# A change to a kernel

A Trainium2 kernel in raw Bass. Each change is traced through the code before it is run; then its result is given, and at the end why.

## The inputs

From the reference program:

~~~python
D_MODEL = 1024
BATCH = 1
SEQ = 512
DEPTH = 2
N_MEM = 256
GRID_W = 64
EPS = 1e-6
FOURIER_GROUPS = 4
FOURIER_GROUP_DIM = D_MODEL // 8
FOURIER_WIDTH = FOURIER_GROUPS * FOURIER_GROUP_DIM
NA_HEADS = 4
NA_HEAD_DIM = D_MODEL // 8
NA_WIDTH = NA_HEADS * NA_HEAD_DIM
NA_KH = 8
NA_KW = 16
AB_IN_WIDTH = FOURIER_WIDTH + 3 * NA_WIDTH
AB_OUT_WIDTH = FOURIER_WIDTH + NA_WIDTH
CONV_WIDTH = 3
XA_HEADS = 4
XA_HEAD_DIM = D_MODEL // XA_HEADS
D_FF = 2 * D_MODEL
N_EVEN = (DEPTH + 1) // 2
N_ODD = DEPTH // 2
DEPTH_2 = 1
RET_HEADS = 8
RET_DK = 64
RET_DV = 128
DN_HEADS = 8
DN_DK = 128
DN_DV = 128
CHUNK = 128
SHORT_CONV = 4
FFN_CONV = 3
D_FF_2 = 2816
ROPE_BASE = 10000.0
GN_EPS = 1e-5
RET_QK = RET_HEADS * RET_DK
RET_V = RET_HEADS * RET_DV
DN_QK = DN_HEADS * DN_DK
DN_V = DN_HEADS * DN_DV
SPLITS = (RET_QK, RET_QK, RET_V, RET_V, DN_QK, DN_QK, DN_V, DN_V, DN_HEADS, DN_HEADS, D_MODEL, D_MODEL)
D_IN = sum(SPLITS)
DN_CONV_CH = 2 * DN_QK + DN_V
def setup_inputs(seed=0):
    out = dict(first_inputs(seed))
    for name, value in second_inputs(seed + 1).items():
        if name != "x":
            out[name + "_2"] = value
    return out
def setup_inputs(seed=0):
    import zlib
    import numpy as np
    out = dict(_drawn_inputs(seed))
    spreads = {}
    factors = {'rpb': 8.0,
     'ffn_conv_b': 2.687,
     'ret_norm_g_2': 3.455,
     'dn_norm_g_2': 3.848,
     'ffn_conv_b_2': 8.0}
    for name, (base, spread) in spreads.items():
        noise = np.random.default_rng([zlib.crc32(name.encode()), seed]).standard_normal(out[name].shape)
        drawn = base * np.exp(spread * noise) if base else spread * noise
        out[name] = __import__('jax').numpy.asarray(drawn.astype(out[name].dtype))
    for name, factor in factors.items():
        out[name] = (out[name] * factor).astype(out[name].dtype)
    return out
~~~

## The kernel

This version passes the check below. Parts that the changes do not touch are left out, as marked.

~~~python
from contextlib import ExitStack
import concourse.bass as bass
import numpy as np
from concourse import mybir
F32 = mybir.dt.float32
F32R = mybir.dt.float32r
ACT = mybir.ActivationFunctionType
ALU = mybir.AluOpType
AX = mybir.AxisListType
P = 128
D = 1024
KT = D // P
T = 512
# ... lines 14 to 18 left out
RING = 5
LEAD = RING - 1
KB = 1024
NA_H = 4
# ... lines 23 to 32 stand in the diff
FF2 = 2816
DN_H = 8
NCH = T // P
BIG_SLOTS = 2 * FF2 // P
TAIL = 34 * KB
PARAM_COLS = {}
# ... lines 39 to 54 left out
N_PARAMS = sum(c for _, c in PARAM_COLS.values())
HEAD_COLS = PARAM_COLS["xa0"][0]
# ... lines 57 to 62 stand in the diff
        def sb(name, shape, dt=F32):
            return ctx.enter_context(nc.sbuf_tensor(name, shape, dt))
        def sem(name):
            return ctx.enter_context(nc.semaphore(name))
        H = sb("H", [P, KT, T])
        XH = sb("XH", [P, KT, T], F32R)
        XL = sb("XL", [P, KT, T], F32R)
# ... lines 70 to 73 left out
        R = sb("R", [P, T])
# ... lines 75 to 77 left out
        ACC = sb("ACC", [P, T])
        SQ = sb("SQ", [P, T])
# ... lines 80 to 82 left out
        sm = sb("sm", [P, 128])
        a0 = nc.sbuf_base + (w_hi_at - nc.sbuf_base) % 512
        arena = sb("arena", [P, (BIG_SLOTS * T * 4 + TAIL) // 4])
        ps = ctx.enter_context(nc.psum_tensor("ps", [P, 8, T], F32))
        def at(name, kb, shape, dt=F32):
# ... lines 88 to 95 stand in the diff
            return ap.rearrange("p (u two) -> p two u", two=2)
        def pcol(name, i=0, n=1):
            c = PARAM_COLS[name][0] + i
            return par[:, c:c + n]
        HID = at("HID", 0, [P, BIG_SLOTS, T], F32R)
# ... lines 101 to 106 stand in the diff
        ZC = at("ZC", SCR + 24, [P, NA_H, 4 * P])
        FE = at("FE", SCR + 32, [P, NA_H, 5, P])
# ... lines 109 to 119 stand in the diff
        ML = at("ML", TL + 16, [P, KT, NMEM], F32R)
        MH = at("MH", TL + 26, [P, KT, NMEM], F32R)
        QX = at("QX", SCR, [P, KT, T])
        PX = at("PX", SCR + 16, [P, 2, NCH, NMEM])
        PTX = at("PTX", SCR + 24, [P, 2, 2, T])
        MSQ = at("MSQ", SCR, [P, KT, NMEM])
        MACC = at("MACC", SCR + 8, [P, NMEM])
# ... lines 127 to 141 left out
        RV = at("RV", SCR + 16, [P, NCH, RET_H * P])
# ... lines 143 to 179 left out
        TC = at("TC", 79.5, [P, 4, NCH, DN_H])
# ... lines 181 to 216 left out
        first, count = {}, {}
# ... lines 218 to 234 left out
        x_loaded = [sem(f"x_loaded{i}") for i in range(KT // 2)]
        c_loaded = sem("c_loaded")
        g_loaded = sem("g_loaded")
        x0_loaded = sem("x0_loaded")
        w0_loaded = sem("w0_loaded")
        w0_hi, w0_lo = sem("w0_hi"), sem("w0_lo")
        warm_zero = sem("warm_zero")
# ... lines 242 to 247 stand in the diff
        x_hi = sem("x_hi")
        x_lo = sem("x_lo")
        acc_done = sem("acc_done")
        st_done = sem("st_done")
        ln_done = sem("ln_done")
        r_done = sem("r_done")
# ... lines 254 to 259 stand in the diff
        na_s, na_add, na_mn, na_exp, na_rr, na_p, na_t, na_pt, na_pv = [
            sem(f"na_{x}") for x in ("s", "add", "mn", "exp", "rr", "p", "t", "pt", "pv")]
        y0_hi, y0_lo = sem("y0_hi"), sem("y0_lo")
        b2_sel = sem("b2_sel")
        m_sq, m_acc, m_st, m_ln, m_r, m_hi, m_done = [
            sem(f"m_{x}") for x in ("sq", "acc", "st", "ln", "r", "hi", "done")]
# ... lines 266 to 312 left out
        rows_dram = nc.dram_tensor("rows_dram", (2, DN_H, T), F32, kind="Internal").ap()
        h_dram = nc.dram_tensor("h_dram", (P, KT * T), F32, kind="Internal").ap()
        def gain_of(name, c):
            return sm[:, 100 + c:101 + c] if name is None else pcol(name, c)
# ... lines 317 to 320 left out
        def _(sp):
            def load(mat, k, c_of, slot, freed):
                for s, v in freed:
                    sp.wait_ge(s, v)
                view = mat.rearrange("(k p) n -> p k n", p=P)
                at_col = 0
                for c, width in c_of:
                    sp.dma_start(w_raw[:, slot, :, at_col:at_col + width],
# ... lines 329 to 335 stand in the diff
            for name, mat, nk, groups in phases:
                u0, per = first[name], nk // 2
                if name == "rqk":
                    sp.wait_ge(h_upd, KT * (rp_index["wo1"] + 1))
                    for tab, src in ((COS, "rot_cos"), (SIN, "rot_sin"), (AGE, "age")):
                        sp.dma_start(tab[:, :], ins[src]).then_inc(t_loaded, 16)
                if name == "dab":
                    u = u0
                    sp.wait_ge(w_used, u - RING + 1)
                    view = mat.rearrange("(k p) n -> p k n", p=P)
                    dst = w_raw[:, u % RING, :, :].rearrange("p a (b c) -> p (a b) c", c=P)
# ... lines 347 to 354 left out
                if name == "rv":
                    sp.wait_ge(bn_dve, 4 + KT)
                    sp.dma_start(h_dram, H[:, :, :].rearrange("p k t -> p (k t)")).then_inc(h_saved, 16)
                for g in range(len(groups)):
                    if name == "wo2" and g == 1:
                        sp.wait_ge(dn_dve, 4)
                        sp.wait_ge(h_saved, 16)
                        sp.dma_start(H[:, :, :].rearrange("p k t -> p (k t)"), h_dram).then_inc(h_back, 16)
                    for k in range(per):
# ... lines 364 to 367 left out
                        if name == "out0" and (g, k) == (0, per - 1):
                            sp.wait_ge(f1_done, NA_H)
# ... lines 370 to 387 stand in the diff
                sp.dma_start(ov[:, k, :], H[:, k, :]).then_inc(out_stored, 16)
            sp.wait_ge(out_stored, 16 * KT)
        @block.gpsimd
        def _(pool):
            nc.gpsimd.memset(eps_c[:, 0:1], EPS)
            nc.gpsimd.memset(eps_c[:, 1:2], GN_EPS).then_inc(pad_zero, 1)
            def lo(u):
                s = u % RING
                pool.wait_ge(hi_done, u)
                nc.gpsimd.tensor_tensor(w_lo[:, s, :, :], w_raw[:, s, :, :], w_hi[:, s, :, :].bitcast(F32),
                                        ALU.subtract).then_inc(lo_done, 1)
            for j in range(2):
                pool.wait_ge(w0_hi, j + 1)
                nc.gpsimd.tensor_tensor(w_lo[:, 0, j, :], w_raw[:, 0, j, :], w_hi[:, 0, j, :].bitcast(F32),
                                        ALU.subtract).then_inc(lo_done if j else w0_lo, 1)
# ... lines 403 to 426 stand in the diff
        def _(act):
            state = {"split": 0}
            def split(u):
                s = u % RING
                act.wait_ge(w_loaded[s], load_value[u])
                nc.scalar.activation(w_hi[:, s, :, :], w_raw[:, s, :, :], ACT.Copy).then_inc(hi_done, 1)
# ... lines 433 to 436 left out
            def norm_inputs(j, c, gain):
                nc.scalar.activation(ACC[:, :] if c == 0 else SQ[:, :], H[:, c, :], ACT.Square).then_inc(sq_done, 1)
                if gain is None:
                    if c >= 2:
                        act.wait_ge(acc2_done, c - 1)
                    nc.scalar.activation(ACC2[:, :] if c == 0 else SQ2[:, :], H[:, c, :], ACT.Square,
                                         scale=pcol("final1", c)).then_inc(sq2_done, 1)
# ... lines 444 to 455 left out
            def rms(name, columns=False):
# ... lines 457 to 461 left out
                if name in BY_TOKEN:
                    nc.scalar.activation(LNC[:, :], ps[:, bank + 1, 0:NCH], ACT.Ln, bias=eps_c[:, 0:1]).then_inc(lnc_done, 1)
                nc.scalar.activation(LNT[:, :], ps[:, bank, :], ACT.Ln, bias=eps_c[:, 0:1]).then_inc(ln_done, 1)
                act.wait_ge(ln_done, n + 1)
                nc.scalar.activation(R[:, :], LNT[:, :], ACT.Exp, scale=-0.5).then_inc(r_done, 1)
# ... lines 467 to 476 stand in the diff
            state["split"] = 1
            for c in range(KT):
                if c == 0:
# ... lines 480 to 486 stand in the diff
                elif c == 1:
                    act.wait_ge(w_loaded[0], 16)
# ... lines 489 to 495 stand in the diff
            rms("in0")
            split_to(first["in0"] + count["in0"] + LEAD)
# ... lines 498 to 532 stand in the diff
                u0 = first[f"kv{l}"]
                for g in range(4):
# ... lines 535 to 537 left out
                    if g < 2:
                        nc.scalar.activation(KX[:, 4 * g:4 * g + 4, :], ps[:, b:b + 4, 0:NMEM], ACT.Copy).then_inc(kv_out, 1)
                    else:
                        nc.scalar.activation(VX[:, :, (g - 2) * T:(g - 1) * T], ps[:, b:b + 2, :], ACT.Copy).then_inc(kv_out, 1)
            def cross(l):
                def xe(h):
# ... lines 544 to 547 left out
                    for t in range(NCH):
                        b = 2 * (h % 2) + t // 2
                        nc.scalar.activation(PX[:, h % 2, t, :], ps[:, b, (t % 2) * NMEM:(t % 2 + 1) * NMEM],
                                             ACT.Exp, bias=sm[:, 48 + 4 * (h % 2) + t:49 + 4 * (h % 2) + t],
                                             scale=SCALE_X,
                                             accum_out=sm[:, 56 + 4 * (h % 2) + t:57 + 4 * (h % 2) + t]
# ... lines 554 to 567 left out
            def ffn(l):
# ... lines 569 to 571 left out
                b0 = PARAM_COLS[f"ffn_b{l}"][0]
                for g in range(ng):
                    split_to(u0 + 4 * g + 4 + LEAD)
                    for q in range(2):
                        act.wait_ge(ffn_dve, g * FD + nd + 6 + q)
                        nc.scalar.activation(EG[:, q, :], CV[:, q, :], ACT.Gelu,
                                             bias=par[:, b0 + 2 * g + q:b0 + 2 * g + q + 1]).then_inc(ffn_act, 1)
# ... lines 579 to 611 left out
            def retention():
# ... lines 613 to 616 left out
                half = P // 4
# ... lines 618 to 635 left out
                for h in range(RET_H):
# ... lines 637 to 643 left out
                    nc.scalar.activation(RLN[:, :], ps[:, 3 * (h % 2) + 1, :], ACT.Ln, scale=float(D) / P,
                                         bias=eps_c[:, 1:2]).then_inc(ret_ln, 1)
# ... lines 646 to 789 left out
        def _(pe):
# ... lines 791 to 869 left out
            pe.wait_ge(in0_z, 3)
# ... lines 871 to 878 left out
            pe.wait_ge(in0_z, 7)
            for g in range(NA_H):
                pe.wait_ge(f1_out, g + 1)
                for i in range(4):
                    half = slice((i // 2) * (T // 2), (i // 2 + 1) * (T // 2))
# ... lines 884 to 917 stand in the diff
                if after is not None:
# ... lines 919 to 923 left out
            def kv(l):
                u0 = first[f"kv{l}"]
                rp = KT * (rp_index[f"out{l}"] + 1)
                pe.wait_ge(m_done, 2)
                for g in range(4):
                    if g < 2:
                        pe.wait_ge(h_upd, rp - 4 + 4 * g)
# ... lines 931 to 951 left out
            def cross(l):
# ... lines 953 to 974 left out
                def xv(h):
# ... lines 976 to 986 left out
            def ffn(l):
# ... lines 988 to 993 left out
                for g in range(2, ng):
                    pe.wait_ge(ffn_dve, nd + FD * (g - 2) + 8)
                    group(u0 + 4 * g, 4, 4 * (g % 2), XH, XL)
# ... lines 997 to 1000 left out
                      lambda kt: [(ffn_dve, nd + FD * (kt // 2 + 1))])
# ... lines 1002 to 1008 stand in the diff
                    for g in range(6):
                        if g == 0:
                            group(u0, 4, 0, XH, XL, x_ready("in1"), after=stats("in1"))
# ... lines 1012 to 1255 left out
        def _(dve):
            def over(ap, n):
                return ap.unsqueeze(1).broadcast_to([P, n, ap.shape[-1]])
# ... lines 1259 to 1263 left out
            def norm_inputs(j, c, gain):
# ... lines 1265 to 1274 left out
                nc.vector.scalar_tensor_tensor(out=XL[:, c, :], in0=H[:, c, :], scalar=gain_of(gain, c),
                                               in1=XH[:, c, :].bitcast(F32), op0=ALU.mult,
                                               op1=ALU.subtract).then_inc(x_lo, 1)
            def residual(name, flip=0):
                j = rp_index[name]
                by_row = name == "down2"
                for g in range(2):
                    if not (by_row and g):
                        dve.wait_ge(w_used, first[name] + count[name] // 2 * (g + 1))
                    for c in range(4 * g, 4 * g + 4):
                        if by_row and g:
                            dve.wait_ge(row_done, c - 3)
                        nc.vector.tensor_tensor(H[:, c, :], ps[:, (c + flip) % 8, :], H[:, c, :],
                                                ALU.add).then_inc(h_upd, 1)
                        if c > 4 * g:
                            norm_inputs(j + 1, c - 1, gain_after[name])
# ... lines 1291 to 1296 stand in the diff
                    dve.wait_ge(x0_loaded, 16)
# ... lines 1298 to 1304 stand in the diff
                    add_square(0, c)
            dve.wait_ge(c_loaded, 32)
            nc.vector.tensor_tensor(sm[:, 100:100 + KT], pcol("final1", 0, KT), pcol("mix2", 0, KT),
                                    ALU.mult).then_inc(g12_done, 1)
            def fold():
                half = T // 2
                dve.wait_ge(in0_z, 1)
                a, b = AB[:, 0, :, :], AB[:, 1, :, :]
                nc.vector.tensor_tensor(a, Z[:, :, 0:half], Z[:, :, half:T], ALU.add).then_inc(fold_done, 1)
                nc.vector.tensor_tensor(b, Z[:, :, 0:half], Z[:, :, half:T], ALU.subtract).then_inc(fold_done, 1)
                nc.vector.memset(FE[:, :, 1, 0:1], 0.0).then_inc(fold_done, 1)
                nc.vector.memset(FE[:, :, 4, 1:P], 0.0).then_inc(fold_done, 1)
                dve.wait_ge(fold_done, 2)
                for i, (x, op) in enumerate(((a, ALU.add), (a, ALU.subtract), (b, ALU.subtract), (b, ALU.add))):
                    nc.vector.tensor_tensor(FE[:, :, i, 1:P], x[:, :, 1:P], mirrored(x), op).then_inc(fold_done, 1)
                for i, x, t in ((0, a, 0), (2, b, 0), (3, b, P), (4, a, P)):
                    nc.vector.tensor_copy(FE[:, :, i, 0:1], x[:, :, t:t + 1]).then_inc(fold_done, 1)
            u0 = first["in0"]
            dve.wait_ge(r_done, 1)
            dve.wait_ge(rc_done, 1)
# ... lines 1325 to 1339 stand in the diff
            for g in range(NA_H):
# ... lines 1341 to 1374 stand in the diff
            dve.wait_ge(m_r, 1)
            for k in range(KT):
                mm = nc.vector.scalar_tensor_tensor(out=M[:, k, :], in0=M[:, k, :], scalar=pcol("mem", k),
# ... lines 1378 to 1380 left out
            nc.vector.tensor_tensor(ML[:, :, :], M[:, :, :], MH[:, :, :].bitcast(F32), ALU.subtract).then_inc(m_done, 1)
# ... lines 1382 to 1456 left out
            def conv_mixer():
# ... lines 1458 to 1462 left out
                for q in range(2):
# ... lines 1464 to 1488 left out
                    nc.vector.tensor_tensor(TY[:, :, :], bank(2), over(R[:, :], 4), ALU.mult).then_inc(cm_dve, 1)
                    dve.wait_ge(cm_dve, n + 16)
                    nc.vector.tensor_tensor(TY[:, :, :], TY[:, :, :], CVC[:, :, :], ALU.mult).then_inc(cm_dve, 1)
# ... lines 1492 to 1497 stand in the diff
                    conv_mixer()
# ... lines 1499 to 1505 left out
            def scaled(dst, b, done):
                nc.vector.tensor_tensor(dst, banks(b), over(R[:, :], 4), ALU.mult).then_inc(done, 1)
            def retention():
# ... lines 1509 to 1521 left out
                for g in range(2):
                    rotate(g, (RQ, RK)[g])
                    dve.wait_ge(w_used, first["rv"] + 4 * g + 4)
                    part = RV[:, :, g * T:(g + 1) * T]
# ... lines 1526 to 1768 left out
            def block2():
                between()
                retention()
                for g in range(2):
                    part = slice(4 * g, 4 * g + 4)
# ... lines 1774 to 1789 left out
                for g in range(2):
                    part = slice(4 * g, 4 * g + 4)
# ... lines 1792 to 1800 left out
                for g in range(2):
                    part = slice(4 * g, 4 * g + 4)
# ... lines 1803 to 1824 left out
def shape_constants():
    c = {}
    ident = np.eye(P)
    half = P // 4
    m = np.arange(P)
    causal = np.where(np.arange(P)[None, :] >= np.arange(P)[:, None], 0.0, -1e30)
    tiles = {"ident": ident, "ones": np.full((P, P), 1.0 / D), "causal": causal}
# ... lines 1832 to 1844 left out
    odd = 2 * np.pi * ((s[:, None] * (2 * u[None, :] + 1)) % T) / T
    seq = np.stack([np.cos(even), -np.sin(even), np.cos(odd), -np.sin(odd)], axis=1)
    sign = 1.0 - 2.0 * (u % 2)
    seq[0, 1], seq[0, 3] = sign, -sign
    c["fourier_seq"] = seq.astype(np.float32)
    g = np.arange(P)
# ... lines 1851 to 1856 stand in the diff
    f = {"mem": feat(a["mem_norm_g"]), "final1": feat(a["final_norm_g"]), "mix2": feat(a["g_mix_2"][0]),
# ... lines 1858 to 1860 left out
         "a_log": np.pad(a["dn_a_log_2"].T, ((0, P - DN_H), (0, 0))),
         "dt_bias": np.pad(a["dn_dt_bias_2"].T, ((0, P - DN_H), (0, 0)))}
    for l in range(2):
        f[f"mix{l}"] = feat(a["mix_norm_g"][l])
        f[f"xa{l}"] = feat(a["xa_norm_g"][l])
# ... lines 1866 to 1874 stand in the diff
    return {k: np.ascontiguousarray(v) for k, v in out.items()}
# ... lines 1876 to 1878 left out
LOG_GAMMA = [float(np.log(1.0 - 2.0 ** (-5.0 - h))) for h in range(RET_H)]
SCALE_NA = float(P) ** -0.5
SCALE_X = float(2 * P) ** -0.5
# ... lines 1882 to 1884 left out
def build(nc, arrays):
    ins = {n: nc.dram_tensor(n, a.shape, F32, kind="ExternalInput").ap() for n, a in arrays.items()}
# ... lines 1887 to 1896 left out
~~~

## The check

Each version is built for the chip and then run in the instruction-level simulator with its race detector on. The run must end, and the outputs must be finite and agree with the reference within bounds. A version can fail by a data race, a semaphore race, a deadlock, NaN or inf, wrong values, a read of memory that it has not written, or a refusal by the build. The simulator fills memory that was never written with NaN and refuses most reads of bytes that still belong to an earlier tile.

## Change 1, to the kernel above

~~~diff
--- before.py
+++ after.py
@@ -23,10 +23,9 @@
 GRID_W = 64
 ROWS = T // GRID_W
 NA_KH, NA_KW = 8, 16
+NA_Q = 16
 RPB_W = 2 * NA_KW - 1
-RPB_PAD = GRID_W - NA_KW
-RPB_PW = RPB_W + 2 * RPB_PAD
-NA_ROWS = 2 * NA_KH - 2
+RPB_SIDE = 8
 XA_H = 4
 FF1 = 2048
 RET_H = 8
@@ -57,6 +56,7 @@
 CONSTS = {"ident": 0, "ones": 1, "causal": 2}
 N_CONST = len(CONSTS)
 LEVELS = (1, 2, 4, 8, 16, 32, 64)
+NA_WIDE = (192, 256)
 def program(nc, ins, out):
     ctx = ExitStack()
     with ctx:
@@ -88,8 +88,18 @@
             return nc.alloc_sbuf_tensor_at(name, shape, dt, offset=a0 + int(kb * KB))
         ident = cst[:, CONSTS["ident"], :]
         ones = cst[:, CONSTS["ones"], :]
-        def backwards(ap):
-            return bass.AP(ap.tensor, ap.offset + P - 1, [list(ap.ap[0]), [P, T // P], [-1, P]])
+        def by_column(ap):
+            return bass.AP(ap.tensor, ap.offset + P - 1, [list(ap.ap[0]), [-1, ROWS], [P, NCH], [-ROWS, NA_Q]])
+        def reversed_half(ap, side):
+            return bass.AP(ap.tensor, ap.offset + P - 1 - 64 * side, [list(ap.ap[0]), [P, NCH], [-1, ROWS], [-ROWS, 8]])
+        def block_half(ap, side):
+            return ap.rearrange("p (t b r c) -> p t b r c", t=NCH, b=2, r=ROWS)[:, :, side]
+        def in_rows(ap):
+            return ap.rearrange("p (i t j) -> p i t j", i=ROWS, t=NCH)
+        def natural(ap):
+            return ap.rearrange("p (r b c) -> p r b c", r=ROWS, b=8)
+        def blocks(ap):
+            return ap.rearrange("p (b r c) -> p r b c", r=ROWS, b=8)
         def mirrored(ap):
             return bass.AP(ap.tensor, ap.offset + T // 2 - 1, [list(ap.ap[0]), list(ap.ap[1]), [-1, P - 1]])
         def by_parity(ap):
@@ -101,6 +111,7 @@
         Y0, SCR, TL = 0, 32, 88
         YH = HID[:, 0:KT, :]
         YL = HID[:, KT:2 * KT, :]
+        XP = at("XP", 0, [P, KT, T])
         Q = at("Q", SCR, [P, NA_H, T])
         K = at("K", SCR + 8, [P, NA_H, T])
         V = at("V", SCR + 16, [P, NCH, NA_H * P])
@@ -109,11 +120,13 @@
         FC = at("FC", SCR + 42, [P, 4, T // 2])
         AB = at("AB", SCR + 46, [P, 2, NA_H, T // 2])
         GC = at("GC", TL + 14, [P, 2 * P])
-        B2 = at("B2", TL, [P, NA_H, NA_ROWS, GRID_W])
+        BE = at("BE", TL, [P, NA_H, 2, 3, ROWS, 8])
+        BI = at("BI", TL + 6, [P, NA_H, 4, ROWS, 8])
         Z = at("Z", TL + 16, [P, NA_H, T])
         S = at("S", SCR + 24, [P, 2, T])
         PR = at("PR", SCR + 28, [P, 2, T])
-        PT = at("PT", SCR + 32, [P, 2, NCH, T])
+        PT = at("PT", SCR + 32, [P, 2, NCH, P])
+        VC = at("VC", TL + 26, [P, 4, NA_H * P])
         KX = at("KX", TL, [P, KT, NMEM])
         VX = at("VX", TL + 8, [P, 2, D])
         M = at("M", TL + 16, [P, KT, NMEM])
@@ -242,6 +255,7 @@
         m_loaded = sem("m_loaded")
         f_loaded = sem("f_loaded")
         b_loaded = sem("b_loaded")
+        h_loaded = sem("h_loaded")
         out_stored = sem("out_stored")
         h_upd = sem("h_upd")
         sq_done = sem("sq_done")
@@ -254,6 +268,7 @@
         lnc_done, rc_done = sem("lnc_done"), sem("rc_done")
         in0_z = sem("in0_z")
         fold_done = sem("fold_done")
+        vc_done = sem("vc_done")
         f1_done = sem("f1_done")
         f1_out = sem("f1_out")
         f2_done = sem("f2_done")
@@ -329,7 +344,7 @@
                                  view[:, 2 * k:2 * k + 2, c:c + width]
                                  ).then_inc(w_loaded[slot], 16)
                     at_col += width
-            xv = ins["xT"].rearrange("(k p) t -> p k t", p=P)
+            xv = ins["xB"].rearrange("(k p) t -> p k t", p=P)
             w0 = phases[0][1].rearrange("(k p) n -> p k n", p=P)
             sp.dma_start(w_raw[:, 0, 0, :], w0[:, 0, 0:UC]).then_inc(w0_loaded, 16)
             sp.dma_start(w_raw[:, 0, 1, :], w0[:, 1, 0:UC]).then_inc(w_loaded[0], 16)
@@ -370,18 +385,16 @@
                             mv = ins["memT"].rearrange("(k p) t -> p k t", p=P)
                             sp.dma_start(M[:, :, :], mv).then_inc(m_loaded, 16)
                         if 1 <= u < KT // 2:
-                            sp.dma_start(H[:, 2 * u:2 * u + 2, :], xv[:, 2 * u:2 * u + 2, :]).then_inc(x_loaded[u], 16)
+                            sp.dma_start(XP[:, 2 * u:2 * u + 2, :], xv[:, 2 * u:2 * u + 2, :]).then_inc(x_loaded[u], 16)
                         if u == KT // 2 - 1:
                             sp.dma_start(cst[:, :, :], ins["consts"]).then_inc(c_loaded, 16)
                             sp.dma_start(par[:, HEAD_COLS:N_PARAMS], ins["params"][:, HEAD_COLS:N_PARAMS]).then_inc(c_loaded, 16)
                     if name == "in0" and g == 1:
                         sp.dma_start(FC[:, :, :], ins["fourier_seq"]).then_inc(f_loaded, 16)
+                        sp.dma_start(H[:, :, :], ins["xT"].rearrange("(k p) t -> p k t", p=P)).then_inc(h_loaded, 16)
                         sp.dma_start(GC[:, :], ins["fourier_grp"]).then_inc(f_loaded, 16)
-                        rp = ins["rpb"]
-                        for h in range(NA_H):
-                            for i in range(2):
-                                src = bass.AP(rp.tensor, (h * 15 + i) * RPB_PW, [[1, GRID_W], [RPB_PW, NA_ROWS], [1, GRID_W]])
-                                sp.dma_start(B2[GRID_W * i:GRID_W * (i + 1), h, :, :], src).then_inc(b_loaded, 16)
+                        for tab, src in ((BE[:, :, :, :, :, :], "bias_edge"), (BI[:, :, :, :, :], "bias_inner")):
+                            sp.dma_start(tab, ins[src]).then_inc(b_loaded, 16)
             ov = out.rearrange("(k p) t -> p k t", p=P)
             for k in range(KT):
                 sp.wait_ge(fin_dve, k + 1)
@@ -403,24 +416,23 @@
             early = first["out0"]
             for u in range(1, early):
                 lo(u)
-            pool.wait_ge(b_loaded, 16 * 2 * NA_H)
-            n = 0
-            for i in range(2):
-                half = B2[GRID_W * i:GRID_W * (i + 1), :, :, :].rearrange("p h s c -> p (h s) c")
-                lowc = half[:, :, 0:GRID_W - NA_KW]
-                nc.gpsimd.affine_select(out=lowc, in_=lowc, compare_op=ALU.is_ge, fill=-1e30,
-                                        base=NA_KW // 2 - (GRID_W - 1),
-                                        pattern=[[0, NA_H * NA_ROWS], [1, GRID_W - NA_KW]],
-                                        channel_multiplier=1).then_inc(b2_sel, 1)
-                n += 1
-                pool.wait_ge(b2_sel, n)
-                high = half[:, :, NA_KW:GRID_W]
-                nc.gpsimd.affine_select(out=high, in_=high, compare_op=ALU.is_ge, fill=-1e30,
-                                        base=NA_KW // 2 - 1 - NA_KW + GRID_W - 1,
-                                        pattern=[[0, NA_H * NA_ROWS], [-1, GRID_W - NA_KW]],
-                                        channel_multiplier=-1).then_inc(b2_sel, 1)
-                n += 1
-                pool.wait_ge(b2_sel, n)
+            pool.wait_ge(b_loaded, 32)
+            def keep(tab, base, sign):
+                nc.gpsimd.affine_select(out=tab, in_=tab, compare_op=ALU.is_ge, fill=-1e30, base=base,
+                                        pattern=[[0, NA_H], [0, ROWS], [sign * 8, 8]],
+                                        channel_multiplier=sign).then_inc(b2_sel, 1)
+            def from_column(tab, x0, low):
+                keep(tab, 8 * (x0 - low), 1)
+            def to_column(tab, x0, high):
+                keep(tab, 8 * (high - x0) + 7, -1)
+            from_column(BE[:, :, 0, 0, :, :], 0, 7)
+            to_column(BE[:, :, 0, 2, :, :], 16, 22)
+            from_column(BE[:, :, 1, 0, :, :], 0, 15)
+            to_column(BE[:, :, 1, 2, :, :], 16, 30)
+            from_column(BI[:, :, 3, :, :], 0, 15)
+            from_column(BI[:, :, 0, :, :], 8, 15)
+            to_column(BI[:, :, 1, :, :], 16, 30)
+            to_column(BI[:, :, 2, :, :], 24, 30)
             for u in range(early, n_units):
                 lo(u)
         @block.scalar
@@ -467,10 +479,10 @@
                 if name in BY_TOKEN:
                     act.wait_ge(lnc_done, BY_TOKEN.index(name) + 1)
                     nc.scalar.activation(RC[:, :], LNC[:, :], ACT.Exp, scale=-0.5).then_inc(rc_done, 1)
-            xv = ins["xT"].rearrange("(k p) t -> p k t", p=P)
-            nc.scalar.dma_start(H[:, 0, :], xv[:, 0, :]).then_inc(x0_loaded, 16)
+            xv = ins["xB"].rearrange("(k p) t -> p k t", p=P)
+            nc.scalar.dma_start(XP[:, 0, :], xv[:, 0, :]).then_inc(x0_loaded, 16)
             nc.scalar.dma_start(par[:, 0:HEAD_COLS], ins["params"][:, 0:HEAD_COLS]).then_inc(g_loaded, 16)
-            nc.scalar.dma_start(H[:, 1, :], xv[:, 1, :]).then_inc(x_loaded[0], 16)
+            nc.scalar.dma_start(XP[:, 1, :], xv[:, 1, :]).then_inc(x_loaded[0], 16)
             act.wait_ge(pad_zero, 1)
             nc.scalar.activation(sm[:, 127:128], eps_c[:, 0:1], ACT.Square)
             act.wait_ge(g_loaded, 16)
@@ -480,7 +492,7 @@
                     act.wait_ge(x0_loaded, 16)
                 else:
                     act.wait_ge(x_loaded[c // 2], 16)
-                nc.scalar.activation(XH[:, c, :], H[:, c, :], ACT.Copy, scale=gain_of("mix0", c)).then_inc(x_hi, 1)
+                nc.scalar.activation(XH[:, c, :], XP[:, c, :], ACT.Copy, scale=gain_of("mix0", c)).then_inc(x_hi, 1)
                 if c == 0:
                     act.wait_ge(w0_loaded, 16)
                     nc.scalar.activation(w_hi[:, 0, 0, :], w_raw[:, 0, 0, :], ACT.Copy).then_inc(w0_hi, 1)
@@ -489,7 +501,7 @@
                     nc.scalar.activation(w_hi[:, 0, 1, :], w_raw[:, 0, 1, :], ACT.Copy).then_inc(w0_hi, 1)
                 if c >= 2:
                     act.wait_ge(acc_done, c - 1)
-                nc.scalar.activation(ACC[:, :] if c == 0 else SQ[:, :], H[:, c, :], ACT.Square).then_inc(sq_done, 1)
+                nc.scalar.activation(ACC[:, :] if c == 0 else SQ[:, :], XP[:, c, :], ACT.Square).then_inc(sq_done, 1)
                 if c % 2:
                     split_to(min(c // 2 + 2, RING))
             act.wait_ge(c_loaded, 32)
@@ -498,35 +510,42 @@
             for g in range(NA_H):
                 act.wait_ge(f1_done, g + 1)
                 nc.scalar.activation(ZC[:, g, :], ps[:, g, :], ACT.Copy).then_inc(f1_out, 1)
+            act.wait_ge(in0_z, 7)
+            for half, tile, src in ((0, 0, 1), (64, 3, 2), (0, 1, 2), (64, 1, 0), (0, 2, 3), (64, 2, 1)):
+                nc.scalar.activation(VC[half:half + 64, tile, :], V[half:half + 64, src, :], ACT.Copy).then_inc(vc_done, 1)
             for g in range(NA_H):
                 act.wait_ge(f2_done, g + 1)
                 nc.scalar.activation(by_parity(YH[:, g, :]), ps[:, 4 + g, :].rearrange("p (two u) -> p two u", two=2),
                                      ACT.Copy).then_inc(y0_hi, 1)
-            def na_e(i):
-                act.wait_ge(na_mn, i + 1)
-                if i >= 2:
-                    act.wait_ge(na_t, i - 1)
-                nc.scalar.activation(PR[:, i % 2, :], S[:, i % 2, :], ACT.Exp, bias=sm[:, i:i + 1], scale=-1.0,
-                                     accum_out=sm[:, 16 + i:17 + i]).then_inc(na_exp, 1)
+            def na_e(s):
+                act.wait_ge(na_mn, s + 1)
+                if s >= 2:
+                    act.wait_ge(na_t, s - 1)
+                w = NA_WIDE[s % 2]
+                for k in range(2):
+                    i = 2 * s + k
+                    nc.scalar.activation(PR[:, s % 2, k * w:(k + 1) * w], S[:, s % 2, k * w:(k + 1) * w], ACT.Exp,
+                                         bias=sm[:, i:i + 1], scale=-1.0,
+                                         accum_out=sm[:, 16 + i:17 + i]).then_inc(na_exp, 1)
+            def na_probs(s):
+                act.wait_ge(na_t, s + 1)
+                if s >= 2:
+                    act.wait_ge(na_pv, s - 1)
+                n = 3 + s % 2
+                nc.scalar.activation(PT[:, s % 2, 0:n, :], ps[:, 2 + s % 2, 0:n * P].rearrange("p (k q) -> p k q", q=P),
+                                     ACT.Copy).then_inc(na_pt, 1)
             def na_out(h):
-                act.wait_ge(na_pv, h + 1)
-                nc.scalar.activation(YH[:, NA_H + h, :].rearrange("p (t q) -> p t q", q=P), backwards(ps[:, 4 + h, :]),
-                                     ACT.Copy).then_inc(y0_hi, 1)
+                act.wait_ge(na_pv, 2 * h + 2)
+                nc.scalar.activation(in_rows(YH[:, NA_H + h, :]), by_column(ps[:, 4 + h, :]), ACT.Copy).then_inc(y0_hi, 1)
             na_e(0)
-            for i in range(16):
-                if i + 1 < 16:
-                    na_e(i + 1)
-                h, t = i // 4, i % 4
-                act.wait_ge(na_t, i + 1)
-                if h >= 2:
-                    act.wait_ge(na_pv, h - 1)
-                nc.scalar.activation(PT[:, h % 2, :, t * P:(t + 1) * P],
-                                     ps[:, 2 + i % 2, :].rearrange("p (k q) -> p k q", k=NCH),
-                                     ACT.Copy).then_inc(na_pt, 1)
-                if t == 0 and h >= 1:
-                    na_out(h - 1)
+            for s in range(2 * NA_H):
+                if s + 1 < 2 * NA_H:
+                    na_e(s + 1)
+                na_probs(s)
+                if s >= 3 and s % 2:
+                    na_out(s // 2 - 1)
             act.wait_ge(m_loaded, 16)
-            act.wait_ge(na_s, 16)
+            act.wait_ge(na_s, 2 * NA_H)
             nc.scalar.activation(MSQ[:, :, :], M[:, :, :], ACT.Square).then_inc(m_sq, 1)
             na_out(NA_H - 1)
             def kv_evac(l):
@@ -884,34 +903,53 @@
                     mm = nc.tensor.matmul(ps[:, 4 + g, half], ZC[:, g, i * P:(i + 1) * P], FC[:, i, :],
                                           start=i % 2 == 0, stop=i % 2 == 1)
                 mm.then_inc(f2_done, 1)
-            def scores(i):
-                h, t = i // 4, i % 4
-                if i >= 2:
-                    pe.wait_ge(na_add, i - 1)
-                nc.tensor.matmul(ps[:, i % 2, :], Q[:, h, t * P:(t + 1) * P], K[:, h, :],
-                                 start=True, stop=True).then_inc(na_s, 1)
-            def values(h):
-                pe.wait_ge(na_pt, 4 * h + 4)
-                pe.wait_ge(y0_lo, h + 1)
-                for k in range(NCH):
-                    mm = nc.tensor.matmul(ps[:, 4 + h, :], V[:, k, h * P:(h + 1) * P], PT[:, h % 2, k, :],
-                                          start=k == 0, stop=k == NCH - 1)
+            def scores(s):
+                h = s // 2
+                if s >= 2:
+                    pe.wait_ge(na_add, s - 1)
+                if s % 2 == 0:
+                    for k, (t, b0) in enumerate(((0, 0), (3, 5))):
+                        mm = nc.tensor.matmul(ps[:, 0, k * 192:(k + 1) * 192], Q[:, h, t * P:(t + 1) * P],
+                                              K[:, h, 64 * b0:64 * b0 + 192], start=True, stop=True)
+                else:
+                    for k, t in enumerate((1, 2)):
+                        near = K[:, h, P * t:P * (t + 1)]
+                        far = bass.AP(near.tensor, near.offset + P, [list(near.ap[0]), [-192, 2], [1, 64]])
+                        for n, keys in enumerate((near, far)):
+                            mm = nc.tensor.matmul(ps[:, 1, k * 256 + n * P:k * 256 + (n + 1) * P], Q[:, h, t * P:(t + 1) * P],
+                                                  keys, start=True, stop=True)
+                mm.then_inc(na_s, 1)
+            def transposes(s):
+                pe.wait_ge(na_p, s + 1)
+                if s >= 2:
+                    pe.wait_ge(na_pt, s - 1)
+                for k in range(3 + s % 2):
+                    mm = nc.tensor.transpose(ps[:, 2 + s % 2, k * P:(k + 1) * P], PR[:, s % 2, k * P:(k + 1) * P], ident)
+                mm.then_inc(na_t, 1)
+            def values(s):
+                h = s // 2
+                hc = slice(h * P, (h + 1) * P)
+                pe.wait_ge(na_pt, s + 1)
+                if s % 2 == 0:
+                    pe.wait_ge(y0_lo, h + 1)
+                    if s == 0:
+                        pe.wait_ge(vc_done, 8)
+                    parts = ((0, V[:, 0, hc], 0, VC[:, 0, hc], 1), (3, V[:, 3, hc], 2, VC[:, 3, hc], 1))
+                else:
+                    parts = ((1, V[:, 1, hc], 0, VC[:, 1, hc], 1), (2, V[:, 2, hc], 2, VC[:, 2, hc], 3))
+                for t, v0, c0, v1, c1 in parts:
+                    nc.tensor.matmul(ps[:, 4 + h, t * P:(t + 1) * P], v0, PT[:, s % 2, c0, :], start=True, stop=False)
+                    mm = nc.tensor.matmul(ps[:, 4 + h, t * P:(t + 1) * P], v1, PT[:, s % 2, c1, :], start=False, stop=True)
                 mm.then_inc(na_pv, 1)
             scores(0)
             scores(1)
-            for i in range(16):
-                h = i // 4
-                if i + 2 < 16:
-                    scores(i + 2)
-                if i % 4 == 0 and i:
-                    values(h - 1)
-                pe.wait_ge(na_p, i + 1)
-                if i >= 2:
-                    pe.wait_ge(na_pt, i - 1)
-                for k in range(NCH):
-                    mm = nc.tensor.transpose(ps[:, 2 + i % 2, k * P:(k + 1) * P], PR[:, i % 2, k * P:(k + 1) * P], ident)
-                mm.then_inc(na_t, 1)
-            values(NA_H - 1)
+            for s in range(2 * NA_H):
+                transposes(s)
+                if s + 2 < 2 * NA_H:
+                    scores(s + 2)
+                if s:
+                    values(s - 1)
+            values(2 * NA_H - 1)
             def residual(name, units, xh, xl, ready, after=None):
                 u = first[name]
                 group(u, units, 0, xh, xl, ready, after=after)
@@ -1002,7 +1040,7 @@
                 group(u0 + nf // 2, nf // 2, 4, HID[:, 0:nf, :], HID[:, nf:2 * nf, :])
             for l in range(2):
                 if l == 0:
-                    pe.wait_ge(na_pt, 16)
+                    pe.wait_ge(na_pt, 2 * NA_H)
                     residual("out0", 4, YH, YL, lambda kt: [(y0_lo, 8)], after=mem_stat)
                 else:
                     u0 = first["in1"]
@@ -1291,6 +1329,8 @@
                     if not (by_row and g):
                         norm_inputs(j + 1, 4 * g + 3, gain_after[name])
             nc.vector.memset(LNT[:, 0:2 * P], 0.0).then_inc(warm_zero, 1)
+            nc.vector.memset(VC[64:P, 0, :], 0.0).then_inc(vc_done, 1)
+            nc.vector.memset(VC[0:64, 3, :], 0.0).then_inc(vc_done, 1)
             dve.wait_ge(g_loaded, 16)
             for c in range(KT):
                 if c == 0:
@@ -1298,7 +1338,7 @@
                 else:
                     dve.wait_ge(x_loaded[c // 2], 16)
                 dve.wait_ge(x_hi, c + 1)
-                nc.vector.scalar_tensor_tensor(out=XL[:, c, :], in0=H[:, c, :], scalar=gain_of("mix0", c),
+                nc.vector.scalar_tensor_tensor(out=XL[:, c, :], in0=XP[:, c, :], scalar=gain_of("mix0", c),
                                                in1=XH[:, c, :].bitcast(F32), op0=ALU.mult,
                                                op1=ALU.subtract).then_inc(x_lo, 1)
                 if c >= 1:
@@ -1325,15 +1365,19 @@
             for g, dst in enumerate((Z, Q, K)):
                 dve.wait_ge(w_used, u0 + 4 * g + 4)
                 b = 4 * (g % 2)
-                if dst is not Q:
-                    nc.vector.tensor_tensor(dst[:, :, :], ps[:, b:b + 4, :], over(R[:, :], 4), ALU.mult).then_inc(in0_z, 1)
-                    if dst is Z:
-                        fold()
-                    continue
-                for h in range(NA_H):
-                    q_done = nc.vector.tensor_tensor(backwards(Q[:, h, :]), ps[:, b + h, :].rearrange("p (t q) -> p t q", q=P),
-                                                     R[:, :].rearrange("p (t q) -> p t q", q=P), ALU.mult)
-                q_done.then_inc(in0_z, 1)
+                if dst is Z:
+                    for g2 in range(NA_H):
+                        done = nc.vector.tensor_tensor(natural(Z[:, g2, :]), blocks(ps[:, b + g2, :]), blocks(R[:, :]), ALU.mult)
+                    done.then_inc(in0_z, 1)
+                    fold()
+                elif dst is Q:
+                    for h in range(NA_H):
+                        for side in range(2):
+                            done = nc.vector.tensor_tensor(reversed_half(Q[:, h, :], side), block_half(ps[:, b + h, :], side),
+                                                           block_half(R[:, :], side), ALU.mult)
+                    done.then_inc(in0_z, 1)
+                else:
+                    nc.vector.tensor_tensor(K[:, :, :], ps[:, b:b + 4, :], over(R[:, :], 4), ALU.mult).then_inc(in0_z, 1)
             dve.wait_ge(w_used, u0 + 16)
             for t in range(NCH):
                 nc.vector.tensor_scalar(V[:, t, :], ps[:, 4 + t, :], RC[:, t:t + 1], None, ALU.mult).then_inc(in0_z, 1)
@@ -1341,34 +1385,42 @@
                 dve.wait_ge(y0_hi, g + 1)
                 nc.vector.tensor_tensor(by_parity(YL[:, g, :]), ps[:, 4 + g, :].rearrange("p (two u) -> p two u", two=2),
                                         by_parity(YH[:, g, :].bitcast(F32)), ALU.subtract).then_inc(y0_lo, 1)
-            def na_a(i):
-                h, t = i // 4, i % 4
-                dve.wait_ge(na_s, i + 1)
-                if i >= 2:
-                    dve.wait_ge(na_exp, i - 1)
-                s0 = NA_KH - 2 - 2 * t
-                nc.vector.scalar_tensor_tensor(out=S[:, i % 2, :], in0=ps[:, i % 2, :], scalar=-SCALE_NA,
-                                               in1=B2[:, h, s0:s0 + ROWS, :].rearrange("p r c -> p (r c)"),
+            def na_a(s):
+                h, w = s // 2, NA_WIDE[s % 2]
+                dve.wait_ge(na_s, s + 1)
+                if s >= 2:
+                    dve.wait_ge(na_exp, 2 * (s - 1))
+                got = ps[:, s % 2, 0:2 * w].rearrange("p (k x) -> p k x", k=2)
+                into = S[:, s % 2, 0:2 * w].rearrange("p (k x) -> p k x", k=2)
+                if s % 2:
+                    bias = over(BI[:, h, :, :, :].rearrange("p b r c -> p (b r c)"), 2)
+                else:
+                    bias = BE[:, h, :, :, :, :].rearrange("p k b r c -> p k (b r c)")
+                nc.vector.scalar_tensor_tensor(out=into, in0=got, scalar=-SCALE_NA, in1=bias,
                                                op0=ALU.mult, op1=ALU.subtract).then_inc(na_add, 1)
-                dve.wait_ge(na_add, i + 1)
-                nc.vector.tensor_reduce(sm[:, i:i + 1], S[:, i % 2, :], AX.X, ALU.min).then_inc(na_mn, 1)
+                dve.wait_ge(na_add, s + 1)
+                nc.vector.tensor_reduce(sm[:, 2 * s:2 * s + 2], into, AX.X, ALU.min).then_inc(na_mn, 1)
+            def na_norm(s):
+                w = NA_WIDE[s % 2]
+                dve.wait_ge(na_exp, 2 * s + 2)
+                nc.vector.reciprocal(sm[:, 32 + 2 * s:34 + 2 * s], sm[:, 16 + 2 * s:18 + 2 * s]).then_inc(na_rr, 1)
+                dve.wait_ge(na_rr, s + 1)
+                part = PR[:, s % 2, 0:2 * w].rearrange("p (k x) -> p k x", k=2)
+                nc.vector.tensor_tensor(part, part, sm[:, 32 + 2 * s:34 + 2 * s].unsqueeze(2).broadcast_to([P, 2, w]),
+                                        ALU.mult).then_inc(na_p, 1)
             def na_out(h):
                 dve.wait_ge(y0_hi, NA_H + h + 1)
-                nc.vector.tensor_tensor(YL[:, NA_H + h, :].rearrange("p (t q) -> p t q", q=P), backwards(ps[:, 4 + h, :]),
-                                        YH[:, NA_H + h, :].bitcast(F32).rearrange("p (t q) -> p t q", q=P),
-                                        ALU.subtract).then_inc(y0_lo, 1)
-            dve.wait_ge(b2_sel, 4)
+                nc.vector.tensor_tensor(in_rows(YL[:, NA_H + h, :]), by_column(ps[:, 4 + h, :]),
+                                        in_rows(YH[:, NA_H + h, :].bitcast(F32)), ALU.subtract).then_inc(y0_lo, 1)
+            dve.wait_ge(b2_sel, 8)
             na_a(0)
-            for i in range(16):
-                if i + 1 < 16:
-                    na_a(i + 1)
-                dve.wait_ge(na_exp, i + 1)
-                nc.vector.reciprocal(sm[:, 32 + i:33 + i], sm[:, 16 + i:17 + i]).then_inc(na_rr, 1)
-                dve.wait_ge(na_rr, i + 1)
-                nc.vector.tensor_scalar(PR[:, i % 2, :], PR[:, i % 2, :], sm[:, 32 + i:33 + i], None,
-                                        ALU.mult).then_inc(na_p, 1)
-                if i % 4 == 1 and i > 1:
-                    na_out(i // 4 - 1)
+            for s in range(2 * NA_H):
+                if s + 1 < 2 * NA_H:
+                    na_a(s + 1)
+                na_norm(s)
+                if s >= 4 and s % 2 == 0:
+                    na_out(s // 2 - 2)
+            na_out(NA_H - 2)
             dve.wait_ge(m_sq, 1)
             nc.vector.tensor_reduce(MACC[:, :], MSQ[:, :, :].rearrange("p k t -> p t k"), AX.X, ALU.add).then_inc(m_acc, 1)
             na_out(NA_H - 1)
@@ -1492,6 +1544,7 @@
                     dve.wait_ge(cm_act, q + 1)
                     nc.vector.tensor_tensor(YL[:, 4 * q:4 * q + 4, :], TY[:, :, :],
                                             YH[:, 4 * q:4 * q + 4, :].bitcast(F32), ALU.subtract).then_inc(cm_dve, 1)
+            dve.wait_ge(h_loaded, 16)
             residual("out0")
             for l in range(2):
                 if l == 1:
@@ -1851,6 +1904,14 @@
     ang = 2 * np.pi * ((g[:, None] * g[None, :]) % P) / P
     c["fourier_grp"] = (np.concatenate([np.cos(ang), np.sin(ang)], axis=1) / np.sqrt(T * P)).astype(np.float32)
     return {k: np.ascontiguousarray(v) for k, v in c.items()}
+def windowed(rpb, width, first):
+    p = np.arange(P)
+    padded = np.pad(rpb, ((0, 0), (0, 0), (RPB_SIDE, RPB_SIDE)))
+    row = np.arange(ROWS)[None, :] + (p % ROWS)[:, None]
+    col = np.arange(width)[None, :] + (p // ROWS)[:, None] + first + RPB_SIDE
+    tab = padded[:, row[:, :, None], col[:, None, :]]
+    tab = tab.reshape(NA_H, P, ROWS, width // 8, 8)
+    return tab.transpose(1, 0, 3, 2, 4)
 def lay_out(inputs):
     a = {k: np.asarray(v) for k, v in inputs.items()}
     feat = lambda v: v.reshape(-1, P).T
@@ -1866,9 +1927,12 @@
         f[f"ffn{l}"] = feat(a["ffn_norm_g"][l])
         f[f"ffn_w{l}"] = feat(a["ffn_conv_w"][l])
         f[f"ffn_b{l}"] = feat(a["ffn_conv_b"][l])
-    out = {"xT": a["x"][0].T, "memT": a["mem"][0].T,
+    out = {"xT": a["x"][0].T,
+           "xB": a["x"][0].reshape(ROWS, 8, 8, D).transpose(1, 0, 2, 3).reshape(T, D).T,
+           "memT": a["mem"][0].T,
            "params": np.concatenate([f[n] for n in PARAM_COLS], axis=1),
-           "rpb": np.pad(a["rpb"][0], ((0, 0), (0, 0), (RPB_PAD, RPB_PAD)))}
+           "bias_edge": np.stack([windowed(a["rpb"][0], 24, 0), windowed(a["rpb"][0], 24, -8)], axis=2),
+           "bias_inner": windowed(a["rpb"][0], 32, -8)[:, :, [1, 2, 3, 0]]}
     for n in WEIGHTS:
         out[n] = a[n]
     out.update(shape_constants())
~~~

### Trace

1. Hunks in order.
 - Constants: NA_Q, RPB_SIDE, NA_WIDE replace the padded-table constants.
 - Views: `by_column`, `reversed_half`, `block_half`, `in_rows`, `natural`, `blocks` replace `backwards`.
 - Arena: XP at 0 KiB; BE at TL, BI at TL+6, VC at TL+26; PT shrinks.
 - Semaphores `h_loaded`, `vc_done`.
 - SP: xB goes to XP, H is loaded later, two bias loads replace eight.
 - Pool: eight `affine_select`s.
 - ACT: norm reads XP; VC copies; softmax by 8 steps.
 - PE: windowed scores, transposes, values.
 - DVE: VC memsets, Z/Q evacuation, `na_a`, `na_norm`, `na_out`, a wait on `h_loaded`.
 - Host: `windowed`, xB, bias arrays.

2. Token order. xB is `reshape(ROWS, 8, 8, D).transpose(1,0,2,3)`, so a permuted token is 64b+8r+c for column 8b+c. Z returns through `blocks` to `natural`, where token 64r+8b+c is written. K and V stay in block order. V takes RC per permuted token, so the statistics agree. A 128-query tile t covers columns 16t to 16t+15.

3. Query reversal. `block_half(.,side)` gives [p,t,r,c] at 128t+64side+8r+c. `reversed_half` writes 128t+127-64side-r-8c. So the query at column 8side+c, row r has index p=127-8(8side+c)-r, giving p//8=15-col and p%8=7-r. `by_column` reads 127-i+128t-8j for row i, column j: the same map. `in_rows` is 64i+16t+j, which is natural order. All views have at most four dims, partition included.

4. Bias. `windowed` uses row index r+(p%8)=r_k+7-r_q, in 0 to 14, right for 15 rows. For a tile at column 16t and keys starting at K0, the needed column index is k-q+15 with k=K0+x, q=16t+15-p//8, so x+p//8+K0-16t. For t=0, K0=0: first=0. For t=3, blocks 5 to 7, K0=40: first=-8. For inner tiles K0=16t-8: first=-8, 32 wide. These match the arrays. Padding 8 per side gives 47 columns; the largest index is 31+15-8+8=46. In range.

5. Mask. The neighbourhood start is clip(q-8, 0, 48) in the old select: lower columns keep where p+c-63+8≥0 in reversed order, upper likewise, clipped at the borders by selecting only part columns. With d=index=k-q+15, the interior window is k-q in [-8,7], so d in [7,22].
 Old rule: lowc covers key columns 0 to 47, condition p+c≥55; p=63-q, so c-q≥-8. High covers c 16 to 63, condition, with c=16+x, 7-16+63-x-p≥0, so 54-x≥63-q, which is x≤q-9, c≤q+7. So a key below 16 is never cut high, and a key above 47 never cut low.
 For t=0 every key below 16 may be far above q, kept; only x≥16 needs d≤22; key x in 16 to 23. Low cut: q up to 15, c≥q-8, that is d≥7, needed for c<7, so the first block only.

6. The calls. `from_column(BE[:, :, 0, 0], 0, 7)` gives base -56, +8 per c, +p: p+8c≥56, so p//8+c≥7. Good. `to_column(.,16,22)`: base 48+7=55, 55-8c-p≥0, so p//8+c≤6, and d=p//8+c+16≤22. Good.
 For t=3, d=x+p//8-8, d≥7 means x+p//8≥15: low=15 on block 0 (keys 40 to 47). Keys 48 and up are never cut low. d≤22 gives x+p//8≤30: blocks at 16 to 23 cut by 30. At x in 8 to 15, x+p//8≤30 always holds. For t=0, x 8 to 15 is kept both ways.
 Inner: x0=0 low 15, x0=8 low 15, x0=16 high 30, x0=24 high 30. Order `[1,2,3,0]` puts x0=0 at index 3, 8 at 0, 16 at 1, 24 at 2. The calls match. For t=1, K0=8: x0=0 holds keys 8 to 15, whose high cut never matters, and x0=24 is keys 32 to 39, all under 48. For t=2, keys 24 to 55: the x0=24 block holds keys 48 to 55, low cut not applied. Good. Keys outside the windows: t=0 reaches 15+7=22<24; t=3 starts at min(48,q-8)≥40; t=1 covers 8 to 38. Complete.

7. Key order for inner tiles. near = blocks 2t, 2t+1 (x0=8,16); far offset P from near with step -192: blocks 2t+2 (x0=24), then 2t-1 (x0=0). Result [8,16,24,0], equal to BI's order. The pattern [-192,2] is an element step in one partition.

8. Values. Odd step: PT column 0 is near, multiplied by V[t]; column 1 holds blocks 2t+2, 2t-1. VC[1]: lower half from V[2] lower (block 4), upper from V[0] upper (block 1). For t=1, 2t+2=4, 2t-1=1. Good. For t=2: VC[2] has V[3] lower (block 6), V[1] upper (block 3), used for `VC[:, 2, hc]` with c0=2, c1=3. But the tuple is `(2, V[:,2,hc], 2, VC[:,2,hc], 3)`: good.
 Even step: width 192 twice fills 3 transposes; column 0 is blocks 0,1; column 1 is tile 0's block 2, then tile 3's block 5; column 2 is blocks 6,7. VC[0] lower from V[1] lower (block 2), upper zero. VC[3] upper from V[2] upper (block 5), lower zero. Tile 3's pairs use `VC[:, 3, hc], 1`. Good: zeros kill the other tile's finite probabilities.

9. PSUM transposes: n=3 or 4 into bank 2 or 3; ACT copies 0:n*P. `start=True` matmuls in one bank at disjoint columns: each clears bits, but every accumulation pair in `values` runs start then stop before the next start, so nothing is lost (the Trainium skill: bits cleared, not data).

10. Space overlaps. BE is 4*2*3*64*4=6144 bytes, TL to +6. BI is 4*4*64*4=4096, to +10. GC at +14 takes 1 KiB; Z +16 to +24; VC 4*512*4=8 KiB, +26 to +34, equal to TAIL. M at +16 to +24; ML +16 to +24 or so; MH +26 to +34 overlaps VC. Who orders MH's write after the last VC read? MH is written after `m_r`, with the mem statistic on PE after `residual("out0")` starts (`after=mem_stat`), and PE issues that after every `values`; waits on y0_lo 8 need the last na_pv. ACT's wait lines are hidden, but the m_r chain passes through PE's mem_stat, in program order after values. Closed. The writer of KX over BE/BI comes after kv, later still.

11. XP at 0 to 16 KiB lies under YH (HID slots 0 to 7). YH is first written by ACT after f2; XL reads of XP by DVE end at x_lo 8, on which PE's in0 matmuls depend. ACT's own reads precede. Does anything else use arena 0 early? The left-out `add_square` uses ACC/SQ. Closed. H load on SP comes in in0 g==1; first reader is `residual("out0")` after `h_loaded`. Readers of H elsewhere, ACT Squares, follow h_upd.

12. b_loaded: two loads of 16 =32; Pool waits 32. Do the selects need mutual waits? They touch disjoint blocks. b2_sel 8 is the full count. BE/BI are read by DVE after it. vc_done: two memsets plus six copies =8, all needed. DVE and ACT both increment, but only the total is waited on. The ACT copies wait `in0_z` 7: Z, Q, K, 4 V =7.
 VC's first writes at TL+26 by the DVE memset precede everything, and nothing else is printed there early.

13. S/PR reuse. `na_a(s)` waits na_exp 2(s-1), so both Exps of s-2 are done. `na_e(s)` waits na_t s-1, transposes of s-2 done. `transposes(s)` waits na_pt s-1. `scores(s)` waits na_add s-1. `na_probs(s)` waits na_pv s-1. Exact at s=2: 1 each.
 Does S at SCR+24 overlap ZC, or PT at SCR+32 FE? ZC's last readers are f2 matmuls; S's first write waits na_s 1, which PE increments after them in order. FE is read by PE earlier. PR likewise. PT is 2*4*128*4=4 KiB, +32 to +36.

14. Order and deadlock. PE: T0, S2, T1, S3, V0, T2, S4, V1, ... `values(2)` waits y0_lo 2, from fourier. Do banks 4 to 7 collide? values(s) into bank 4+h waits y0_lo h+1, the fourier YL for g=h done by DVE; ACT's read precedes it. Scores(0) writes bank 0 while ACT's f1 and DVE's V reads (banks 4 to 7) are done by earlier waits.
 DVE s=4: na_a(5), na_norm(4), na_out(0) waits y0_hi 5. ACT na_out(0) at s=3 waits na_pv 2, from V1 issued in PE's s=2 trip. V1 needs na_pt 2. Fine. DVE s=6 na_out(1); then na_out(2); then na_out(3) after m_sq. ACT s=7 gives na_out(2), needing na_pv 6, V5 in trip 6. ACT m_sq waits na_s 8. No cycle: ACT s=5 na_out(1) waits na_pv 4, V3 in PE trip 4, after T4, which needs na_p 5; DVE na_norm(4) precedes its na_out(0). ACT at s=3 waiting na_pv 2 needs V1 only, after T2, S4; S4 needs na_add 3. Fine.

15. MSQ at SCR to +8 overwrites Q, guarded by na_s 8. MACC at SCR+8 overwrites K: after m_sq. Good. M at TL+16 overwrites Z, after f1_done 4. `out0` reads YH/YL at 0 to 32 KiB.
 
16. `na_norm`: the reciprocal spans two columns in sm; accum columns 16 to 31, reciprocal 32 to 47. In-place multiply has two SBUF inputs at partition 0. ACT copies into VC cross from partition 0..63 to 0..63 only. The DVE memsets start at 64 and 0. FP32 everywhere. Operand dims for BE bias: [p, k, 192]; contiguous. Within BE[:, :, 0, 0, :, :]: strides h, r, c: three free dims, and affine_select has a three-entry pattern.

17. Weighing: the riskiest new access is MH over VC; `mem_stat` sits behind the last `values` in PE order. No printed line breaks. The forecast is that the version passes, with remaining doubt in unseen early arena users and XP.

Verdict before the run: it passes the check (chance of passing: 80 in 100).

### Result

The version passed the check. It also gave the right result on a Trainium2 chip.

## Why change 1 passed

A near version was refused by the build:

~~~text
AssertionError: scalar_tensor_tensor: in1 lowers to [[4096, 128], [8, 8], [64, 8], [1, 8]], which has 3 free dimensions of more than one element; the compiler back end takes at most two besides the partition dimension (contiguous dimensions merge: slice or rearrange the operand so that they do, or issue one scalar_tensor_tensor per outer index) (the compiler back end: "ScalarTensorTensor instruction requires 2D or 3D inputs")
  line 1938, in kernel: build(nc, arrays)
  line 1932, in build: program(nc, ins, out)
  line 1278, in program: @block.vector
  line 1324, in _: nc.vector.scalar_tensor_tensor(out=blocks(XL[:, c, :]), in0=natural(H[:, c, :]), scalar=gain_of("mix0", c),
~~~

From that version to this one (the hunks that bear on the fault; 10 others are left out):

~~~diff
--- before.py
+++ after.py
@@ -117,4 +112,5 @@
         YH = HID[:, 0:KT, :]
         YL = HID[:, KT:2 * KT, :]
+        XP = at("XP", 0, [P, KT, T])
         Q = at("Q", SCR, [P, NA_H, T])
         K = at("K", SCR + 8, [P, NA_H, T])
@@ -259,4 +256,5 @@
         f_loaded = sem("f_loaded")
         b_loaded = sem("b_loaded")
+        h_loaded = sem("h_loaded")
         out_stored = sem("out_stored")
         h_upd = sem("h_upd")
@@ -346,5 +345,5 @@
                                  ).then_inc(w_loaded[slot], 16)
                     at_col += width
-            xv = ins["xT"].rearrange("(k p) t -> p k t", p=P)
+            xv = ins["xB"].rearrange("(k p) t -> p k t", p=P)
             w0 = phases[0][1].rearrange("(k p) n -> p k n", p=P)
             sp.dma_start(w_raw[:, 0, 0, :], w0[:, 0, 0:UC]).then_inc(w0_loaded, 16)
@@ -387,5 +386,5 @@
                             sp.dma_start(M[:, :, :], mv).then_inc(m_loaded, 16)
                         if 1 <= u < KT // 2:
-                            sp.dma_start(H[:, 2 * u:2 * u + 2, :], xv[:, 2 * u:2 * u + 2, :]).then_inc(x_loaded[u], 16)
+                            sp.dma_start(XP[:, 2 * u:2 * u + 2, :], xv[:, 2 * u:2 * u + 2, :]).then_inc(x_loaded[u], 16)
                         if u == KT // 2 - 1:
                             sp.dma_start(cst[:, :, :], ins["consts"]).then_inc(c_loaded, 16)
@@ -393,4 +392,5 @@
                     if name == "in0" and g == 1:
                         sp.dma_start(FC[:, :, :], ins["fourier_seq"]).then_inc(f_loaded, 16)
+                        sp.dma_start(H[:, :, :], ins["xT"].rearrange("(k p) t -> p k t", p=P)).then_inc(h_loaded, 16)
                         sp.dma_start(GC[:, :], ins["fourier_grp"]).then_inc(f_loaded, 16)
                         for tab, src in ((BE[:, :, :, :, :, :], "bias_edge"), (BI[:, :, :, :, :], "bias_inner")):
@@ -479,8 +480,8 @@
                     act.wait_ge(lnc_done, BY_TOKEN.index(name) + 1)
                     nc.scalar.activation(RC[:, :], LNC[:, :], ACT.Exp, scale=-0.5).then_inc(rc_done, 1)
-            xv = ins["xT"].rearrange("(k p) t -> p k t", p=P)
-            nc.scalar.dma_start(H[:, 0, :], xv[:, 0, :]).then_inc(x0_loaded, 16)
+            xv = ins["xB"].rearrange("(k p) t -> p k t", p=P)
+            nc.scalar.dma_start(XP[:, 0, :], xv[:, 0, :]).then_inc(x0_loaded, 16)
             nc.scalar.dma_start(par[:, 0:HEAD_COLS], ins["params"][:, 0:HEAD_COLS]).then_inc(g_loaded, 16)
-            nc.scalar.dma_start(H[:, 1, :], xv[:, 1, :]).then_inc(x_loaded[0], 16)
+            nc.scalar.dma_start(XP[:, 1, :], xv[:, 1, :]).then_inc(x_loaded[0], 16)
             act.wait_ge(pad_zero, 1)
             nc.scalar.activation(sm[:, 127:128], eps_c[:, 0:1], ACT.Square)
@@ -1322,6 +1339,6 @@
                     dve.wait_ge(x_loaded[c // 2], 16)
                 dve.wait_ge(x_hi, c + 1)
-                nc.vector.scalar_tensor_tensor(out=blocks(XL[:, c, :]), in0=natural(H[:, c, :]), scalar=gain_of("mix0", c),
-                                               in1=blocks(XH[:, c, :].bitcast(F32)), op0=ALU.mult,
+                nc.vector.scalar_tensor_tensor(out=XL[:, c, :], in0=XP[:, c, :], scalar=gain_of("mix0", c),
+                                               in1=XH[:, c, :].bitcast(F32), op0=ALU.mult,
                                                op1=ALU.subtract).then_inc(x_lo, 1)
                 if c >= 1:
@@ -1528,4 +1545,5 @@
                     nc.vector.tensor_tensor(YL[:, 4 * q:4 * q + 4, :], TY[:, :, :],
                                             YH[:, 4 * q:4 * q + 4, :].bitcast(F32), ALU.subtract).then_inc(cm_dve, 1)
+            dve.wait_ge(h_loaded, 16)
             residual("out0")
             for l in range(2):
@@ -1910,8 +1928,10 @@
         f[f"ffn_w{l}"] = feat(a["ffn_conv_w"][l])
         f[f"ffn_b{l}"] = feat(a["ffn_conv_b"][l])
-    out = {"xT": a["x"][0].T, "memT": a["mem"][0].T,
+    out = {"xT": a["x"][0].T,
+           "xB": a["x"][0].reshape(ROWS, 8, 8, D).transpose(1, 0, 2, 3).reshape(T, D).T,
+           "memT": a["mem"][0].T,
            "params": np.concatenate([f[n] for n in PARAM_COLS], axis=1),
            "bias_edge": np.stack([windowed(a["rpb"][0], 24, 0), windowed(a["rpb"][0], 24, -8)], axis=2),
-           "bias_inner": windowed(a["rpb"][0], 32, -8)}
+           "bias_inner": windowed(a["rpb"][0], 32, -8)[:, :, [1, 2, 3, 0]]}
     for n in WEIGHTS:
         out[n] = a[n]
~~~

The easiest place to break was the permuted norm. The near version wrote `out=blocks(XL[:, c, :])` from `in0=natural(H[:, c, :])` with `in1=blocks(XH[:, c, :].bitcast(F32))`. The message prints that `in1`: `[[4096, 128], [8, 8], [64, 8], [1, 8]]`. `blocks` steps 8, 64 and 1, so its three free dimensions do not merge. The message states the rule: `scalar_tensor_tensor` takes at most two free dimensions of more than one element after merging.

This version moves the permutation to the host array `xB`, loads it into `XP`, and issues `in0=XP[:, c, :]` and `in1=XH[:, c, :].bitcast(F32)`: one run of 512 each. H comes later in natural order, guarded by `dve.wait_ge(h_loaded, 16)` before `residual("out0")`.

The other changed `scalar_tensor_tensor`, in `na_a`, also keeps the rule. Even steps: the BE slice merges into one run of 384, as do `got` and `into`. Odd steps: `over(..., 2)` lowers to two dimensions, a step of 0 and a run of 256. The views that keep three free dimensions after merging, `reversed_half`, `blocks` and `by_column`, go through `tensor_tensor` or `activation`, which this message does not name.

The trace in hindsight. Steps 4 to 8 decided it: indices, masks, key order and VC halves agree on recount. None of the steps tests the two-free-dimension limit: step 3 only counts "at most four dims, partition included", and step 16 examines only the BE bias.

False: step 13, "Exact at s=2: 1 each"; `na_a(2)` waits `na_exp` 2, the other waits are 1. Step 16, "partition 0..63 to 0..63 only"; three of the six VC copies run on partitions 64 to 127. Step 16, "FP32 everywhere"; YH and YL are F32R.

Step 10 (the MH writer and `mem_stat`) and step 11 (`add_square` and the in0 matmuls) rested on left-out lines. The passing check and the right chip result settle these doubts for this version.

To carry over. When a change permutes data through strided views, merge each `scalar_tensor_tensor` operand's dimensions and count the free ones that remain: the build takes at most two. Counting four dimensions with the partition is not that test.
